# A change to a kernel

A Trainium2 kernel in Tile for eight cores. Each change is traced through the code before it is run; then its result is given, and at the end why.

## The inputs

From the reference program:

~~~python
D_MODEL = 1024
BATCH = 1
SEQ = 1024
DEPTH = 1
ATT_HEADS = 8
HEAD_DIM = 64
ATT_WIDTH = ATT_HEADS * HEAD_DIM
CONV_GROUPS = 8
CONV_WIDTH = D_MODEL - ATT_WIDTH
CONV_K = 3
FFN_CONV_K = 3
D_FF = 2816
Q_BLOCK = 128
RMS_EPS = 1e-6
IN_COLS = 3 * ATT_WIDTH + 3 * CONV_WIDTH + 2 * D_MODEL
IN_SPLITS = (ATT_WIDTH, 2 * ATT_WIDTH, 3 * ATT_WIDTH,
             3 * ATT_WIDTH + CONV_WIDTH, 3 * ATT_WIDTH + 2 * CONV_WIDTH,
             3 * ATT_WIDTH + 3 * CONV_WIDTH, 3 * ATT_WIDTH + 3 * CONV_WIDTH + D_MODEL)
kernel_name = "hybrid_stickbreak_shortconv_convffn"
_drawn_inputs = setup_float32
def setup_float32(seed: int = 0) -> dict:
    key = jax.random.key(0)
    ks = jax.random.split(key, 14)
    f32 = jnp.float32
    def nrm(k, shape, fan_in):
        return jax.random.normal(k, shape, f32) * (fan_in ** -0.5)
    def gain(k):
        return 1.0 + 0.05 * jax.random.normal(k, (DEPTH, D_MODEL), f32)
    return {
        "x": jax.random.normal(ks[0], (BATCH, SEQ, D_MODEL), f32),
        "norm_mix_pre": gain(ks[1]),
        "w_in": nrm(ks[2], (DEPTH, D_MODEL, IN_COLS), D_MODEL),
        "conv_mix_w": nrm(ks[3], (DEPTH, CONV_K, CONV_WIDTH), CONV_K),
        "w_att_branch": nrm(ks[4], (DEPTH, ATT_WIDTH, D_MODEL), ATT_WIDTH),
        "w_conv_branch": nrm(ks[5], (DEPTH, CONV_WIDTH, D_MODEL), CONV_WIDTH),
        "w_out": nrm(ks[6], (DEPTH, D_MODEL, D_MODEL), D_MODEL),
        "norm_mix_post": gain(ks[7]),
        "norm_ffn_pre": gain(ks[8]),
        "w_up": nrm(ks[9], (DEPTH, D_MODEL, 2 * D_FF), D_MODEL),
        "conv_ffn_w": nrm(ks[10], (DEPTH, FFN_CONV_K, 2 * D_FF), FFN_CONV_K),
        "w_down": nrm(ks[11], (DEPTH, D_FF, D_MODEL), D_FF),
        "norm_ffn_post": gain(ks[12]),
    }
def setup_float32(seed=0):
    import zlib
    import numpy as np
    out = dict(_drawn_inputs(seed))
    spreads = {}
    factors = {}
    for name, (base, spread) in spreads.items():
        noise = np.random.default_rng([zlib.crc32(name.encode()), seed]).standard_normal(out[name].shape)
        drawn = base * np.exp(spread * noise) if base else spread * noise
        out[name] = __import__('jax').numpy.asarray(drawn.astype(out[name].dtype))
    for name, factor in factors.items():
        out[name] = (out[name] * factor).astype(out[name].dtype)
    return out
def setup_inputs():
    return {k: jnp.asarray(v).astype(jnp.bfloat16) for k, v in setup_float32(0).items()}
~~~

## The kernel

This version passes the check below.

~~~python
import numpy as np
import concourse.bass as bass
from concourse import mybir
from concourse import masks
from concourse.libnrt import PhysicalAddress, get_dma_mask_from_physical, logical_to_physical_core_id
from concourse.replica_groups import get_hbm_peer
dt = mybir.dt
BF = dt.bfloat16
F32 = dt.float32
AF = mybir.ActivationFunctionType
ALU = mybir.AluOpType
ENG = mybir.EngineType
GROUPS = [list(range(8))]
EPS = 1e-6
NB = 66
def input_shard_spec():
    return {"conv_mix_w": (None, None, ("core_a", "core_b", "hbm")), "w_down": (None, "hbm", None)}
def overlap(ap2d, col0, n, stride, width):
    part = list(ap2d.ap)[0]
    return bass.AP(ap2d.tensor, ap2d.offset + col0, [list(part), [stride, n], [1, width]])
def kernel(tc, ins, outs):
    with tc.manual_schedule(engines={ENG.Pool, ENG.SP}):
        body(tc, ins, outs)
def body(tc, ins, outs):
    nc = tc.nc
    x, w_in, w_up, w_down = ins["x"], ins["w_in"], ins["w_up"], ins["w_down"]
    out = outs[0]
    V, S, T, G = nc.vector, nc.scalar, nc.tensor, nc.gpsimd
    pid = nc.sync.partition_id()
    maskdram = nc.inline_tensor(
        np.array([[0.0] * 2 + [1.0] * 2] + [[1.0] * 4] * 7, dtype=np.float32), name="halo_mask")
    def after(later, earlier):
        tc.add_manual_dep(
            later.ins, earlier.ins.name,
            mybir.DependencyInfo(mybir.DependencyClass.Sync, mybir.DependencyReason.DATA),
            reason="pace the weight stream")
    def behind(later, earlier):
        tc.add_manual_dep(
            later.ins, earlier.ins.name,
            mybir.DependencyInfo(mybir.DependencyClass.NoSync, mybir.DependencyReason.DATA),
            reason="issue order")
        return later
    loads = []
    def wload(o, i, lag=4):
        d = nc.sync.dma_start(out=o, in_=i)
        if len(loads) >= lag:
            after(d, loads[-lag])
        loads.append(d)
        return d
    with tc.sbuf_pool(name="keep", bufs=1) as keep, tc.sbuf_pool(name="big", bufs=1) as big, \
            tc.psum_pool(name="ps", bufs=1) as ps:
        def bank(tag, bufs, dtype=F32, cols=512):
            return ps.tile([128, cols], dtype, tag=tag, bufs=bufs, name=tag)
        mm = lambda dtype=F32, cols=512: bank("mm", 2, dtype, cols)
        cur = [0]
        def at(off, shape, dtype, name):
            n = int(np.prod(shape[1:])) * (4 if dtype == F32 else 2)
            cur[0] = off + (n + 31) // 32 * 32
            return big.tile(shape, dtype, name=name, offset=off)
        nxt = lambda shape, dtype, name: at(cur[0], shape, dtype, name)
        R0, R1, R2 = 0, 16384, 32768
        hall = [[at(R0 + 8192 * h + 4096 * q, [128, 8, 4, 64], BF, f"hall{h}{q}") for q in range(2)] for h in range(2)]
        cur[0] = R1
        wT = [nxt([128, 8, 128], BF, f"wT{i}") for i in range(5)]
        xo = nxt([128, 1024], BF, "xo")
        xn = nxt([128, 1024], BF, "xn")
        hmine = [[nxt([128, 4, 64], BF, f"hmine{h}{q}") for q in range(2)] for h in range(2)]
        cur[0] = R2
        wac = nxt([128, 8, 1024], BF, "wac")
        wo = nxt([128, 8, 1024], BF, "wo")
        wu = [nxt([128, 2, 8, 256 if j < 5 else 128], BF, f"wu{j}") for j in range(6)]
        wd = [nxt([128, 1024], BF, f"wd{j}") for j in range(11)]
        R4 = cur[0]
        qz = nxt([128, 1024], BF, "qz")
        kz = nxt([128, 1024], BF, "kz")
        vcb = nxt([128, 1024], BF, "vcb")
        vtok = nxt([128, 8, 128], BF, "vtok")
        cv = nxt([128, 1024], BF, "cv")
        cv2 = nxt([128, 1024], BF, "cv2")
        ut = nxt([128, 1026], BF, "ut")
        es = [nxt([128, 512], F32, f"e{i}") for i in range(3)]
        sps = [nxt([128, 512], BF, f"sp{i}") for i in range(3)]
        ws = [nxt([128, 512], BF, f"w{i}") for i in range(3)]
        tss = [nxt([128, 512], BF, f"ts{i}") for i in range(2)]
        ident = keep.tile([128, 128], BF, name="ident")
        onesm = keep.tile([128, 128], BF, name="onesm")
        g_postB = keep.tile([128, 8, NB], BF, name="g_postB")
        g_ffnB = keep.tile([128, 8, NB], BF, name="g_ffnB")
        pairm = keep.tile([128, 128], F32, name="pairm")
        vecs = keep.tile([128, 160], F32, name="vecs")
        epsc = keep.tile([128, 1], F32, name="epsc")
        mhalf = keep.tile([128, 1], F32, name="mhalf")
        xT = keep.tile([128, 2, 8, NB], BF, name="xT")
        x1T = keep.tile([128, 2, 8, NB], BF, name="x1T")
        h2 = [keep.tile([128, 2, 8, NB], BF, name=f"h2_{h}") for h in range(2)]
        frecv = [keep.tile([128, 512], BF, name=f"frecv{h}") for h in range(2)]
        x1tok = [keep.tile([128, 512], BF, name=f"x1tok{h}") for h in range(2)]
        g_fpost = keep.tile([128, 512], BF, name="g_fpost")
        oc = keep.tile([128, 1026], BF, name="oc")
        gs = keep.tile([128, 2, 1026], BF, name="gs")
        ocin = [keep.tile([128, 8, NB], BF, name=f"ocin{h}") for h in range(2)]
        gsin = [keep.tile([128, 2, 8, NB], BF, name=f"gsin{h}") for h in range(2)]
        ntri = keep.tile([128, 128], BF, name="ntri")
        nones = keep.tile([128, 128], BF, name="nones")
        m01 = keep.tile([128, 128], BF, name="m01")
        mneg = keep.tile([128, 128], BF, name="mneg")
        s1 = keep.tile([90, 128], BF, name="s1")
        s3 = keep.tile([3, 128], BF, name="s3")
        cmix = keep.tile([128, 3], F32, name="cmix")
        hm4 = keep.tile([4, 1], F32, name="hm4")
        xh = keep.tile([4, 1024], BF, name="xh")
        ssq = keep.tile([128, 2], F32, name="ssq")
        rstd = keep.tile([128, 1], F32, name="rstd")
        s0 = keep.tile([8, 128], BF, name="s0")
        g_pre = keep.tile([128, 8], F32, name="g_pre")
        g_post = vecs[:, 8:16]
        g_ffn = vecs[:, 16:24]
        def cw(i, c):
            o = 24 + 33 * (c // 11) + 11 * i + c % 11
            return vecs[:, o:o + 1]
        apid = S.partition_id()
        nc.sync.dma_start(out=xo[0:64, :], in_=x[0, bass.ds(pid * 64, 64), :])
        S.dma_start(out=xo[64:128, :], in_=x[0, bass.ds(apid * 64 + 512, 64), :])
        S.preload_act_table_set("natural_log_exp_and_others")
        V.memset(s3[:], 0.0)
        V.memset(s1[:], 0.0)
        g8 = lambda nm: ins[nm][0].rearrange("(a b) -> a b", b=128)
        nc.sync.dma_start(out=s0[:], in_=g8("norm_mix_pre"))
        def win(t, half, c0, n):
            src = w_in[0].rearrange("(k p) c -> p k c", p=128)
            return wload(wT[t][:, :, half: half + n], src[:, :, bass.ds(c0, n)], lag=6)
        win(0, 0, pid * 64, 64)
        win(0, 64, pid * 64 + 512, 64)
        win(1, 0, pid * 64 + 1024, 64)
        win(1, 64, pid * 64 + 1536, 64)
        pb = pid % 2
        with tc.collective(replica_groups=GROUPS, shared_outs=[t[:] for hh in hall for t in hh], sems=4, stream="h") as cc:
            masks.make_identity(nc, ident[:])
            V.memset(epsc[:], EPS)
            V.memset(mhalf[:], -0.5)
            V.memset(onesm[:], 1.0 / 1024)
            masks.make_lower_triangular(nc, ntri[:], val=-1.0, diag=True)
            G.memset(nones[:], -1.0)
            G.memset(m01[:], 1.0)
            G.affine_select(out=m01[:], in_=m01[:], pattern=[[1, 128]], compare_op=ALU.is_gt,
                            fill=0.0, base=0, channel_multiplier=-1)
            G.memset(mneg[:], 0.0)
            G.affine_select(out=mneg[:], in_=mneg[:], pattern=[[1, 128]], compare_op=ALU.is_gt,
                            fill=-1e30, base=0, channel_multiplier=-1)
            V.memset(oc[:, 0:2], 0.0)
            V.memset(ut[:, 0:2], 0.0)
            V.memset(qz[64:128, :], 0.0)
            V.memset(kz[64:128, :], 0.0)
            V.memset(vtok[:, :, 64:128], 0.0)
            V.memset(gs[:, :, 0:2], 0.0)
            pv0 = bank("av", 2, BF, 1024)
            T.transpose(pv0[:, 0:8], s0[:], ident[0:8, 0:8])
            V.tensor_copy(g_pre[:], pv0[:, 0:8])
            early = bank("P", 2)
            for _ in range(12):
                T.matmul(early[:, 0:256], kz[64:128, 0:128], kz[64:128, 0:256], start=True, stop=True)
            for h in range(2):
                R = slice(64 * h, 64 * h + 64)
                S.activation(xn[R, 0:512], xo[R, 0:512], AF.Square, accum_out=ssq[R, 0:1])
                V.scalar_tensor_tensor(xn[R, 512:1024], xo[R, 512:1024], 1.0, xo[R, 512:1024], op0=ALU.mult, op1=ALU.mult,
                                       accum_out=ssq[R, 1:2])
                V.tensor_tensor(rstd[R], ssq[R, 0:1], ssq[R, 1:2], op=ALU.add)
                S.activation(rstd[R], rstd[R], AF.Ln, bias=epsc[R], scale=1.0 / 1024)
                S.activation(rstd[R], rstd[R], AF.Exp, scale=-0.5)
                V.tensor_scalar(xn[R], xo[R], rstd[R], None, op0=ALU.mult)
                pt = mm(BF, 512)
                for k in range(8):
                    T.transpose(pt[:, k * 64:(k + 1) * 64], xn[R, k * 128:(k + 1) * 128], ident[R, R])
                for q in range(2):
                    hm = V.tensor_tensor(hmine[h][q][:], pt[:, 256 * q:256 * q + 256].rearrange("p (k t) -> p k t", t=64),
                                         g_pre[:, 4 * q:4 * q + 4].unsqueeze(2).to_broadcast([128, 4, 64]), op=ALU.mult)
                    inc = cc.remote_dma_broadcast_einops(
                        hall[h][q][:].rearrange("p r k t -> p r (k t)"), hmine[h][q][:].rearrange("p k t -> p (k t)"),
                        remote_sem=cc.sems[2 * h + q], repeat="R p f -> S p R f")
            for h in range(2):
                for q in range(2):
                    cc.wait_inc(cc.sems[2 * h + q], inc, acquire=[hall[h][q][:]])
        scratch = bank("av", 2)
        for _ in range(10):
            T.matmul(scratch[:, 0:256], hmine[0][0][:, 0:2, :].rearrange("p a b -> p (a b)"),
                     hmine[0][0][:].rearrange("p a b -> p (a b)"), start=True, stop=True)
        def small_vectors():
            pv = mm(BF, 1024)
            T.transpose(pv[:, 0:90], s1[:], ident[0:90, 0:90])
            T.transpose(pv[:, 156:159], s3[:], ident[0:3, 0:3])
            d = V.tensor_copy(vecs[:, 0:90], pv[:, 0:90])
            tc.add_manual_dep(d.ins, hm.ins.name, mybir.DependencyInfo(
                mybir.DependencyClass.NoSync, mybir.DependencyReason.DATA), reason="behind the first norm")
            V.tensor_copy(cmix[:], pv[:, 156:159])
            V.tensor_copy(g_postB[:], g_post.unsqueeze(2).to_broadcast([128, 8, NB]))
            V.tensor_copy(g_ffnB[:], g_ffn.unsqueeze(2).to_broadcast([128, 8, NB]))
        d = win(2, 0, pid * 64 + 2048, 64)
        after(d, hm)
        win(2, 64, pid * 64 + 2560, 64)
        win(3, 0, pid * 128 + 3072, 128)
        win(4, 0, pid * 128 + 4096, 128)
        gpid = G.partition_id()
        gpb = gpid % 2
        G.dma_start(out=s3[:, 64:128], in_=ins["conv_mix_w"][0, :, :])
        G.dma_start(out=xh[0:2, :], in_=x[0, bass.ds((gpid * 64 + 1022) % 1024, 2), :])
        G.dma_start(out=xh[2:4, :], in_=x[0, bass.ds(gpid * 64 + 510, 2), :])
        G.dma_start(out=hm4[:], in_=maskdram[bass.ds(gpid, 1), :].rearrange("a b -> b a"))
        G.dma_start(out=s1[8:16, :], in_=g8("norm_mix_post"))
        G.dma_start(out=s1[16:24, :], in_=g8("norm_ffn_pre"))
        cfw = ins["conv_ffn_w"][0].rearrange("i (c b) -> i c b", b=128)
        for part in range(2):
            for i in range(3):
                c0 = 24 + 33 * part + 11 * i
                G.dma_start(out=s1[c0:c0 + 11, :], in_=cfw[i, bass.ds(gpb * 11 + 22 * part, 11), :])
        for r in range(0, 8, 2):
            wload(wac[0:64, r:r + 2, :], ins["w_att_branch"][0].rearrange("(r c) n -> c r n", c=64)[:, r:r + 2, :])
            wload(wac[64:128, r:r + 2, :], ins["w_conv_branch"][0].rearrange("(r c) n -> c r n", c=64)[:, r:r + 2, :])
        for b in range(2):
            wload(g_fpost[64 * b:64 * b + 64, :],
                  ins["norm_ffn_post"][0:1, 512 * b:512 * b + 512].to_broadcast([64, 512]))
        for k in range(8):
            wload(wo[:, k, :], ins["w_out"][0].rearrange("(k p) n -> p k n", p=128)[:, k, :])
        upv = w_up[0].rearrange("(k p) c -> p k c", p=128)
        for j in range(6):
            n = 256 if j < 5 else 128
            for part in range(2):
                for kk in range(0, 8, 4):
                    wload(wu[j][:, part, kk:kk + 4], upv[:, kk:kk + 4, bass.ds(pb * 1408 + 2816 * part + 256 * j, n)])
        for j in range(11):
            wload(wd[j][:], w_down[0, 128 * j:128 * (j + 1), :])
        def proj(t, h, first=None, between=None):
            p = mm()
            for k in range(8):
                if k == 4 and between is not None:
                    first = between()
                m = T.matmul(p[:].rearrange("p (r t) -> p r t", t=64), wT[t][:, k, :], hall[h][k // 4][:, :, k % 4, :],
                             start=(k == 0), stop=(k == 7))
                if first is not None:
                    behind(m, first)
            return p, m
        cnt = {"e": 0, "sp": 0, "w": 0, "ts": 0}
        def rot(lst, key):
            cnt[key] += 1
            return lst[(cnt[key] - 1) % len(lst)]
        def gate(gi, h, *order):
            p, last = proj(3 + gi, h, *order)
            e = rot(es, "e")
            V.tensor_scalar(e[:], p[:], -80.0, None, op0=ALU.max)
            S.activation(e[:], e[:], AF.Exp, scale=-1.0)
            S.activation(e[:], e[:], AF.Ln, bias=1.0)
            S.activation(gs[:, gi, 2 + 512 * h: 514 + 512 * h], e[:], AF.Exp, scale=-1.0)
            return last
        def exchange(name, heads=None, gates=None):
            bufs = ([ocin[heads][:]] if heads is not None else []) + ([gsin[gates][:]] if gates is not None else [])
            with tc.collective(replica_groups=GROUPS, shared_outs=bufs, sems=1, stream=name) as cc:
                waits = []
                if heads is not None:
                    inc = cc.remote_dma_broadcast_einops(
                        ocin[heads][:], overlap(oc[:], 512 * heads, 8, 64, NB),
                        remote_sem=cc.sems[0], rearrange="R p S f -> S p R f")
                    waits.append((cc.sems[0], inc, ocin[heads]))
                if gates is not None:
                    inc = 0
                    for gi in range(2):
                        inc += cc.remote_dma_broadcast_einops(
                            gsin[gates][:, gi], overlap(gs[:, gi], 512 * gates, 8, 64, NB),
                            remote_sem=cc.sems[0], rearrange="R p S f -> S p R f")
                    waits.append((cc.sems[0], inc, gsin[gates]))
                for sem, inc, buf in waits:
                    cc.wait_inc(sem, inc, acquire=[buf[:]])
        L, H = slice(0, 64), slice(64, 128)
        def qkv(h):
            t0 = 512 * h
            c = slice(t0, t0 + 512)
            p, _ = proj(0, h)
            S.mul(qz[L, c], p[L, :], 0.125)
            (S.copy if h == 0 else V.tensor_copy)(kz[L, c], p[H, :])
            p, _ = proj(1, h)
            V.tensor_copy(vcb[:, c], p[:])
            pvt = mm(BF, 512)
            for j in range(4):
                T.transpose(pvt[:, j * 64:(j + 1) * 64], vcb[L, t0 + 128 * j: t0 + 128 * (j + 1)], ident[0:64, 0:64])
            V.tensor_copy(vtok[:, 4 * h:4 * h + 4, 0:64], pvt[:, 0:256].rearrange("p (j d) -> p j d", d=64))
        def run(gen, value=None):
            try:
                gen.send(value)
                while True:
                    next(gen)
            except StopIteration:
                pass
        last_exp = [None]
        rs_set, rs_ops, gelus = [], [], []
        def table_set(name, *earlier):
            d = S.preload_act_table_set(name)
            for e in earlier:
                behind(d, e)
            return d
        def attention(h):
            t0 = 512 * h
            top = 4 * h + 3
            av = bank("av", 2)
            prev = None
            for i in range(top, -1, -1):
                c0 = max(0, 128 * (i - 4 * h))
                diag = i >= 4 * h
                n = 512 - c0
                cs = slice(c0, 512)
                ki = kz[:, 128 * i:128 * (i + 1)]
                qi = qz[:, t0 + c0: t0 + 512]
                z = bank("z", 2)
                T.matmul(z[:, cs], ki, qi, start=True, stop=True)
                e = rot(es, "e")
                S.activation(e[:, cs], z[:, cs], AF.Exp)
                S.activation(e[:, cs], e[:, cs], AF.Ln, bias=1.0)
                sp = rot(sps, "sp")
                V.scalar_tensor_tensor(sp[:, cs], e[:, cs], 40.0, z[:, cs], op0=ALU.min, op1=ALU.max)
                if diag:
                    V.tensor_tensor(sp[:, c0:c0 + 128], sp[:, c0:c0 + 128], m01[:], op=ALU.mult)
                P = bank("P", 2)
                T.matmul(P[:, cs], ki, qi, start=True, stop=False)
                if diag:
                    T.matmul(P[:, c0:c0 + 128], ident[:], mneg[:], start=False, stop=False)
                if prev is not None:
                    pc = max(0, 128 * (i + 1 - 4 * h))
                    T.matmul(P[:, pc:512], nones[:], prev[:, pc:512], start=False, stop=False)
                T.matmul(P[:, cs], ntri[:], sp[:, cs], start=False, stop=True)
                w = rot(ws, "w")
                last_exp[0] = S.activation(w[:, cs], P[:, cs], AF.Exp)
                vi = vtok[:, i, :]
                if diag:
                    T.matmul(av[:, c0:c0 + 128], vi, w[:, c0:c0 + 128], start=(i == top), stop=False)
                    if n > 128:
                        T.matmul(av[:, c0 + 128:512], vi, w[:, c0 + 128:512], start=False, stop=(i == 0))
                else:
                    T.matmul(av[:], vi, w[:], start=False, stop=(i == 0))
                if i > 0:
                    if prev is None:
                        prev = sp
                    else:
                        nt = rot(tss, "ts")
                        pc = max(0, 128 * (i + 1 - 4 * h))
                        V.tensor_tensor(nt[:, pc:512], prev[:, pc:512], sp[:, pc:512], op=ALU.add)
                        if pc > c0:
                            V.tensor_copy(nt[:, c0:pc], sp[:, c0:pc])
                        prev = nt
            V.tensor_copy(oc[0:64, 2 + t0:2 + t0 + 512], av[0:64, :])
        def conv(h):
            t0 = 512 * h
            p, _ = proj(2, h)
            c = cv[H, t0:t0 + 512]
            S.copy(c, p[0:64, :])
            V.tensor_tensor(ut[H, 2 + t0:514 + t0], p[H, :], c, op=ALU.mult)
            c1, c2_ = cv[H, t0:t0 + 512], cv2[H, 0:512]
            V.tensor_scalar(c1, ut[H, t0:t0 + 512], cmix[H, 0:1], None, op0=ALU.mult)
            V.tensor_scalar(c2_, ut[H, t0 + 1:t0 + 513], cmix[H, 1:2], None, op0=ALU.mult)
            c3 = cv2[H, 512:1024]
            V.tensor_scalar(c3, ut[H, t0 + 2:t0 + 514], cmix[H, 2:3], None, op0=ALU.mult)
            G.tensor_tensor(c1, c1, c2_, op=ALU.add)
            G.tensor_tensor(c1, c1, c3, op=ALU.add)
            G.tensor_tensor(oc[H, 2 + t0:514 + t0], c1, vcb[H, t0:t0 + 512], op=ALU.mult)
        def residual():
            behind(V.tensor_scalar(xh[:], xh[:], hm4[:], None, op0=ALU.mult), last_exp[0])
            pr = mm(BF, 1024)
            for k in range(8):
                T.transpose(pr[:, k * 128:(k + 1) * 128], xo[:, k * 128:(k + 1) * 128], ident[:])
            V.tensor_copy(xT[:, :, :, 2:NB], pr[:].rearrange("p (k h t) -> p h k t", h=2, t=64))
            pr2 = bank("av", 2, BF, 1024)
            for k in range(8):
                T.transpose(pr2[:, k * 4:(k + 1) * 4], xh[:, k * 128:(k + 1) * 128], ident[0:4, 0:4])
            V.tensor_copy(xT[:, :, :, 0:2], pr2[:, 0:32].rearrange("p (k h t) -> p h k t", h=2, t=2))
        def pow_rsqrt(ms):
            v = keep.tile([128, 1], F32, name="pv", tag="pv", bufs=2)
            V.tensor_scalar(v[:], ms, EPS, None, op0=ALU.add)
            y = keep.tile([128, 1], F32, name="py", tag="py", bufs=2)
            G.tensor_tensor(y[:], v[:], mhalf[:], op=ALU.pow)
            return y[:]
        def rsqrt(ms, n, scale=1.0):
            r = keep.tile([128, NB], F32, name="r", tag="r", bufs=4)[:, 0:n]
            ln = S.activation(r, ms, AF.Ln, bias=epsc[:], scale=scale)
            if rs_set:
                behind(ln, rs_set[-1])
            rs_ops.append(S.activation(r, r, AF.Exp, scale=-0.5))
            return r
        def mid(h):
            mg = keep.tile([128, 8, NB], BF, name=f"mg{h}")
            for b in range(2):
                ya, yc = bank("z", 2), bank("P", 2)
                for c in range(4):
                    ct = 4 * b + c
                    for r in range(8):
                        T.matmul(ya[:, c * NB:(c + 1) * NB], wac[0:64, r, ct * 128:(ct + 1) * 128], ocin[h][0:64, r, :],
                                 start=(r == 0), stop=(r == 7))
                        last = T.matmul(yc[:, c * NB:(c + 1) * NB], wac[64:128, r, ct * 128:(ct + 1) * 128], ocin[h][64:128, r, :],
                                 start=(r == 0), stop=(r == 7))
                v3 = lambda p: p[:, 0:4 * NB].rearrange("p (c t) -> p c t", t=NB)
                t1 = keep.tile([128, 4, NB], BF, name="t1", tag="t1", bufs=2)
                t2 = keep.tile([128, 4, NB], BF, name="t2", tag="t2", bufs=2)
                for gi, (t, y) in enumerate(((t1, ya), (t2, yc))):
                    V.tensor_tensor(t[:], v3(y), gsin[h][:, gi, 4 * b:4 * b + 4, :], op=ALU.mult)
                V.tensor_tensor(mg[:, 4 * b:4 * b + 4, :], t1[:], t2[:], op=ALU.add)
            yield last
            ms = bank("av", 2)
            m2 = [bank("z", 2), bank("P", 2)]
            for kb in range(2):
                for b in range(2):
                    for c in range(4):
                        ct = 4 * b + c
                        for k in range(4 * kb, 4 * kb + 4):
                            last = T.matmul(m2[b][:, c * NB:(c + 1) * NB], wo[:, k, ct * 128:(ct + 1) * 128], mg[:, k, :],
                                     start=(k == 0 and c == 0), stop=(k == 7 and c == 3))
            yield last
            m2g = keep.tile([128, 8, NB], F32, name="m2g", tag="m2g", bufs=1)
            for b in range(2):
                sq = keep.tile([128, 4 * NB], BF, name="sq", tag="sq", bufs=2)
                S.activation(sq[:], m2[b][:, 0:4 * NB], AF.Square)
                V.tensor_tensor(m2g[:, 4 * b:4 * b + 4, :], m2[b][:, 0:4 * NB].rearrange("p (c t) -> p c t", t=NB),
                                g_postB[:, 4 * b:4 * b + 4, :], op=ALU.mult)
                for c in range(4):
                    ms_last = T.matmul(ms[:, 0:NB], onesm[:], sq[:, c * NB:(c + 1) * NB],
                             start=(b == 0 and c == 0), stop=(b == 1 and c == 3))
            r1 = rsqrt(ms[:, 0:NB], NB)
            ms2 = bank("av", 2)
            x1h = x1T[:, h]
            sqs = []
            for b in range(2):
                a = keep.tile([128, 4, NB], BF, name="aa", tag="aa", bufs=2)
                cs = slice(4 * b, 4 * b + 4)
                V.tensor_tensor(a[:], m2g[:, cs, :], r1.unsqueeze(1).to_broadcast([128, 4, NB]), op=ALU.mult)
                V.tensor_tensor(x1h[:, cs, :], a[:], xT[:, h, cs, :], op=ALU.add)
                sq = keep.tile([128, 4, NB], BF, name="sq", tag="sq", bufs=2)
                S.activation(sq[:], x1h[:, cs, :], AF.Square)
                sqs.append(sq)
            first = yield ms_last
            for b in range(2):
                for c in range(4):
                    m = T.matmul(ms2[:, 0:NB], onesm[:], sqs[b][:, c, :],
                                 start=(b == 0 and c == 0), stop=(b == 1 and c == 3))
                    if first is not None:
                        behind(m, first)
            r2 = rsqrt(ms2[:, 0:NB], NB)
            hg = keep.tile([128, 8, NB], BF, name="hg", tag="hg", bufs=1)
            V.tensor_tensor(hg[:], x1h, g_ffnB[:], op=ALU.mult)
            V.tensor_tensor(h2[h][:, 0], hg[:], r2.unsqueeze(1).to_broadcast([128, 8, NB]), op=ALU.mult)
        def to_pair(dst, src, name, **hint):
            with tc.collective(replica_groups=GROUPS, shared_outs=[dst], sems=1, stream=name) as cc:
                for arm in tc.SwitchCoreId([ENG.Pool], n=128):
                    peer = get_hbm_peer(arm.pa)
                    cc.remote_dma(dst, src, remote_sem=cc.sems[0], pid=peer.peer_pid,
                                  routing_id=peer.peer_routing_id, dma_engine_mask=peer.peer_dma_mask)
                cc.wait_inc(cc.sems[0], 16, acquire=[dst], **hint)
        qkv(0)
        attention(0)
        qkv(1)
        small_vectors()
        conv(0)
        exchange("o0", heads=0)
        attention(1)
        gate(0, 0)
        gate(1, 0)
        exchange("g0", gates=0)
        conv(1)
        exchange("o1", heads=1)
        behind(V.tensor_tensor(pairm[:, 0:64], ident[:, 0:64], ident[:, 64:128], op=ALU.add), last_exp[0])
        V.tensor_scalar(pairm[:, 64:128], pairm[:, 0:64], 1.0 / 1024, None, op0=ALU.mult)
        V.tensor_copy(pairm[:, 0:64], pairm[:, 64:128])
        m0 = mid(0)
        def halfway():
            residual()
            return next(m0)
        gate(0, 1, next(m0), halfway)
        last_gate = gate(1, 1, None, lambda: next(m0))
        exchange("g1", gates=1)
        run(m0, last_gate)
        to_pair(h2[0][:, 1], h2[0][:, 0], "h2a")
        run(mid(1))
        to_pair(h2[1][:, 1], h2[1][:, 0], "h2b")
        gelu_set = table_set("gelu_apprx_tanh_and_others", last_exp[0], *rs_ops)
        cur[0] = R4
        pT = [nxt([128, 11, 2, 64], BF, f"pT{h}") for h in range(2)]
        t0s = [nxt([128, 2, 64], F32, f"t0_{i}") for i in range(22)]
        gls = [nxt([128, 2, 64], BF, f"gl{i}") for i in range(4)]
        yos = [nxt([128, 512], BF, f"yo{h}") for h in range(2)]
        yts = [nxt([128, 512], F32, f"yt{h}") for h in range(2)]
        fsend = [nxt([128, 512], BF, f"fsend{h}") for h in range(2)]
        fj = nxt([128, 512], BF, "fj")
        yall = [[at(R0 + 8192 * h + 4096 * g, [128, 4, 512], BF, f"yall{h}{g}") for g in range(2)] for h in range(2)]
        for h in range(2):
            for g in range(2):
                G.memset(yall[h][g][:], 0.0)
        tags = [("mm", 2), ("z", 2), ("P", 2)]
        c2 = {"u": 0, "t": 0, "g": 0}
        def up(j, h):
            tag, bufs = tags[c2["u"] % 3]
            c2["u"] += 1
            p = bank(tag, bufs)
            ts = []
            for part in (1, 0):
                u = p[:, part * 2 * NB: (part + 1) * 2 * NB].rearrange("p (s t) -> p s t", t=NB)
                for k in range(8):
                    T.matmul(u, wu[j // 2][:, part, k, (j % 2) * 128:(j % 2) * 128 + 128],
                             h2[h][:, :, k, :], start=(k == 0), stop=(k == 7))
            for part in (1, 0):
                ct = 11 * part + j
                u = p[:, part * 2 * NB: (part + 1) * 2 * NB].rearrange("p (s t) -> p s t", t=NB)
                t0 = t0s[c2["t"] % 22][:]
                c2["t"] += 1
                S.activation(t0, u[:, :, 0:64], AF.Copy, scale=cw(0, ct))
                V.scalar_tensor_tensor(t0, u[:, :, 1:65], cw(1, ct), t0, op0=ALU.mult, op1=ALU.add)
                V.scalar_tensor_tensor(t0, u[:, :, 2:66], cw(2, ct), t0, op0=ALU.mult, op1=ALU.add)
                ts.append(t0)
            gl = gls[c2["g"] % 4][:]
            c2["g"] += 1
            gelus.append(behind(S.activation(gl, ts[0], AF.Gelu_apprx_tanh), gelu_set))
            V.tensor_tensor(pT[h][:, j], gl, ts[1], op=ALU.mult)
        def tokens(h):
            px = mm(BF, 512)
            for k in range(8):
                b = k // 4
                T.transpose(px[64 * b:64 * b + 64, 128 * (k % 4):128 * (k % 4) + 128], x1T[:, h, k, 2:NB], ident[:])
            V.tensor_copy(x1tok[h][:], px[:])
        def down(h):
            fp, f = bank("av", 2), bank("av", 2)
            def part(slot, js):
                for j in js:
                    for b in range(2):
                        T.matmul((f, fp)[slot][64 * b:64 * b + 64, :], pT[h][:, j, slot], wd[j][:, 512 * b:512 * (b + 1)],
                                 start=(j == 0), stop=(j == 10 and slot == 1))
                    yield
            cutat = 11 if h == 0 else 8
            yield from part(1, range(cutat))
            if h == 1:
                yield from part(0, range(cutat))
                yield from part(1, range(cutat, 11))
            sent = S.copy(fsend[h][:], fp[:])
            to_pair(frecv[h][:], fsend[h][:], f"f{h}", expected_ns=1500)
            if h == 1:
                for d in write(0, 1):
                    after(d, sent)
            yield from part(0, range(11) if h == 0 else range(cutat, 11))
            T.matmul(f[:], ident[:], frecv[h][:], start=False, stop=True)
            fs = keep.tile([128, 1], F32, name=f"fs{h}")
            S.activation(fj[:], f[:], AF.Square, accum_out=fs[:])
            V.tensor_tensor(yts[h][:], f[:], g_fpost[:], op=ALU.mult)
            pm = mm()
            T.matmul(pm[:, 0:1], pairm[:], fs[:], start=True, stop=True)
            fr = rsqrt(pm[:, 0:1], 1) if h == 1 else pow_rsqrt(pm[:, 0:1])
            V.scalar_tensor_tensor(yos[h][:], yts[h][:], fr, x1tok[h][:], op0=ALU.mult, op1=ALU.add)
        def send(h):
            with tc.collective(replica_groups=GROUPS, shared_outs=[yall[h][0][:], yall[h][1][:]], sems=2,
                               stream=f"y{h}") as cc:
                for arm in tc.SwitchCoreId([ENG.Pool], n=128):
                    r = arm.logical % 8
                    dst = logical_to_physical_core_id(arm.logical - r, arm.node_id_4)
                    pa = PhysicalAddress.from_phys(dst, node_id=arm.node_id_4)
                    cc.remote_dma(yall[h][r // 4][:, r % 4, :], yos[h][:], remote_sem=cc.sems[r // 4], pid=pa.pnc,
                                  routing_id=pa.rid, dma_engine_mask=get_dma_mask_from_physical(int(arm), dst))
                    if r == 0:
                        for g in range(2):
                            n = sum(get_dma_mask_from_physical(
                                logical_to_physical_core_id(arm.logical + 4 * g + q, arm.node_id_4), dst).bit_count()
                                for q in range(4))
                            cc.wait_inc(cc.sems[g], n, acquire=[yall[h][g][:]], expected_ns=1500)
        def write(h, g):
            ds = []
            for b in range(2):
                o = out[0, 512 * h + 256 * g:512 * h + 256 * g + 256, 512 * b:512 * (b + 1)].rearrange(
                    "(r t) c -> t r c", t=64)
                ds.append(nc.sync.dma_start(out=o, in_=yall[h][g][64 * b:64 * b + 64, :, :]))
            return ds
        for j in range(11):
            up(j, 0)
        def tail0():
            tokens(0)
            yield from down(0)
            send(0)
            write(0, 0)
        t0 = tail0()
        for j in range(11):
            up(j, 1)
            for _ in range(3):
                next(t0, None)
        run(t0)
        rs_set.append(table_set("natural_log_exp_and_others", *gelus))
        tokens(1)
        run(down(1))
        send(1)
        write(1, 0)
        write(1, 1)
~~~

## The check

Each version is built for the chip and then run in the instruction-level simulator with its race detector on. The run must end, and the outputs must be finite and agree with the reference within bounds. A version can fail by a data race, a semaphore race, a deadlock, NaN or inf, wrong values, a read of memory that it has not written, or a refusal by the build. The simulator fills memory that was never written with NaN and refuses most reads of bytes that still belong to an earlier tile. Tile gives a tile its slot at its first write; tiles of one tag take their slots in the order in which the code first writes them, while other ready work may be reordered; a deadlock over slots is found when the kernel is built. The race detector takes semaphore waits and drains, with what follows from them, as order. Queue order serves between TensorE's matmuls and transposes, except in the row-tile case below; on another engine it does not order a compute instruction's write after an earlier compute instruction's read, whatever the distance. It also counts as data races, when nothing orders them, two engines on one PSUM bank and 32-partition quadrant, reads included; two matmuls from different row tiles of one tiling mode into one bank and quadrant; and two Pool instructions in which different Q7 cores both read or both write the same 16 partitions, the cores being counted from each operand's start partition. A wait on an engine's compute instruction covers its earlier compute instructions. Most reads of SBUF or PSUM bytes last written under another tensor's name are refused, padding included.

## Change 1, to the kernel above

~~~diff
--- before.py
+++ after.py
@@ -244,12 +244,15 @@
             return lst[(cnt[key] - 1) % len(lst)]
         def gate(gi, h, *order):
             p, last = proj(3 + gi, h, *order)
-            e = rot(es, "e")
-            V.tensor_scalar(e[:], p[:], -80.0, None, op0=ALU.max)
-            S.activation(e[:], e[:], AF.Exp, scale=-1.0)
-            S.activation(e[:], e[:], AF.Ln, bias=1.0)
-            S.activation(gs[:, gi, 2 + 512 * h: 514 + 512 * h], e[:], AF.Exp, scale=-1.0)
-            return last
+            def finish(earlier=None):
+                e = rot(es, "e")
+                V.tensor_scalar(e[:], p[:], -80.0, None, op0=ALU.max)
+                a = S.activation(e[:], e[:], AF.Exp, scale=-1.0)
+                if earlier is not None:
+                    behind(a, earlier)
+                S.activation(e[:], e[:], AF.Ln, bias=1.0)
+                S.activation(gs[:, gi, 2 + 512 * h: 514 + 512 * h], e[:], AF.Exp, scale=-1.0)
+            return last, finish
         def exchange(name, heads=None, gates=None):
             bufs = ([ocin[heads][:]] if heads is not None else []) + ([gsin[gates][:]] if gates is not None else [])
             with tc.collective(replica_groups=GROUPS, shared_outs=bufs, sems=1, stream=name) as cc:
@@ -392,13 +395,13 @@
                                  start=(r == 0), stop=(r == 7))
                         last = T.matmul(yc[:, c * NB:(c + 1) * NB], wac[64:128, r, ct * 128:(ct + 1) * 128], ocin[h][64:128, r, :],
                                  start=(r == 0), stop=(r == 7))
+                yield last
                 v3 = lambda p: p[:, 0:4 * NB].rearrange("p (c t) -> p c t", t=NB)
                 t1 = keep.tile([128, 4, NB], BF, name="t1", tag="t1", bufs=2)
                 t2 = keep.tile([128, 4, NB], BF, name="t2", tag="t2", bufs=2)
                 for gi, (t, y) in enumerate(((t1, ya), (t2, yc))):
                     V.tensor_tensor(t[:], v3(y), gsin[h][:, gi, 4 * b:4 * b + 4, :], op=ALU.mult)
                 V.tensor_tensor(mg[:, 4 * b:4 * b + 4, :], t1[:], t2[:], op=ALU.add)
-            yield last
             ms = bank("av", 2)
             m2 = [bank("z", 2), bank("P", 2)]
             for kb in range(2):
@@ -455,24 +458,27 @@
         conv(0)
         exchange("o0", heads=0)
         attention(1)
-        gate(0, 0)
-        gate(1, 0)
+        for gi in range(2):
+            gate(gi, 0)[1]()
         exchange("g0", gates=0)
         conv(1)
         exchange("o1", heads=1)
         behind(V.tensor_tensor(pairm[:, 0:64], ident[:, 0:64], ident[:, 64:128], op=ALU.add), last_exp[0])
         V.tensor_scalar(pairm[:, 64:128], pairm[:, 0:64], 1.0 / 1024, None, op0=ALU.mult)
         V.tensor_copy(pairm[:, 0:64], pairm[:, 64:128])
-        m0 = mid(0)
+        m0, m1 = mid(0), mid(1)
+        next(m0)
         def halfway():
             residual()
             return next(m0)
-        gate(0, 1, next(m0), halfway)
-        last_gate = gate(1, 1, None, lambda: next(m0))
+        _, fin0 = gate(0, 1, next(m0), lambda: next(m0))
+        _, fin1 = gate(1, 1, None, halfway)
+        run(m0, next(m1))
+        to_pair(h2[0][:, 1], h2[0][:, 0], "h2a")
+        fin0(rs_ops[-1])
+        fin1(rs_ops[-1])
         exchange("g1", gates=1)
-        run(m0, last_gate)
-        to_pair(h2[0][:, 1], h2[0][:, 0], "h2a")
-        run(mid(1))
+        run(m1)
         to_pair(h2[1][:, 1], h2[1][:, 0], "h2b")
         gelu_set = table_set("gelu_apprx_tanh_and_others", last_exp[0], *rs_ops)
         cur[0] = R4
~~~

### Trace

1. Hunks in order.
 - `gate` keeps `p` (tag `mm`, 2 bufs) unread and returns `(last, finish)`. `finish` takes a slot of `es`, reads `p` on VectorE, and runs Exp, Ln, Exp on ScalarE into `gs`. A NoSync edge on the first Exp is optional.
 - In `mid`, `yield last` moves inside the `b` loop, so four yields replace three.
 - The caller starts m1 early and moves `residual()` to gate(1,1). It also puts `to_pair(... "h2a")` before both finishes and before `exchange("g1")`.
 - Tags touched include `mm`, `z`, `P`, `av`, `sq`, `t1` and `t2`.

2. Generator positions, by hand.
 - m0: the bare `next(m0)` reaches yield 1 (b=0 branch matmuls).
 - The argument `next(m0)` in gate(0,1) reaches yield 2 (b=0 products, b=1 matmuls).
 - `lambda: next(m0)` at k=4 reaches yield 3 (b=1 products, 64 `wo` matmuls).
 - `halfway` at k=4 of gate(1,1) reaches yield 4, `first = yield ms_last`.
 - `run(m0, next(m1))` evaluates `next(m1)` first (m1 yield 1), then sends that matmul into `first`. The send lands on the one yield that takes a value.
 - m1: `run(m1)` sends None into yield 1, which discards it. Then `next` passes 2, 3 and 4, and `first` is None, which the `if` tolerates. No StopIteration escapes.

3. Callers of `gate`. `gate(gi, 0)[1]()` calls finish with None, so no edge is added. `_, fin0` and `_, fin1` unpack pairs, and `last_gate` has no remaining use. `order` is `(None, halfway)` for the second, which matches `first, between`.

4. Is anything read before its writer is traced?
 - `xT` is read by `V.tensor_tensor(x1h[:, cs, :], a[:], xT[:, h, cs, :])`, which lies between yields 3 and 4. `halfway` calls `residual()` before that `next(m0)`, so the write of both halves of `xT` comes first.
 - m0's products read `gsin[0]`, after `exchange("g0")`.
 - m1 yield 1 reads only `ocin[1]`, after `exchange("o1")`. Its first `gsin[1]` read is in `run(m1)`, after `exchange("g1")`.
 - `exchange("g1")` is traced after fin0 and fin1 have written `gs[:, gi, 514:1026]`. Its windows start at column 512, and columns 512 and 513 come from the h=0 gates.
 All reads follow their writers.

5. Tag `mm` has two slots. First writes in order are: conv(1)'s p, gate(0,1)'s p0, gate(1,1)'s p1, residual's pr, then `up`. p0 and p1 are both open when pr is written at k=4 of gate(1,1), so pr needs p0's slot. That slot is released only after `V.tensor_scalar(e[:], p[:], -80.0 ...)` in fin0, which is traced after the whole of m0. But m0 needs `xT`, which needs pr. Is this a cycle?

6. Follow fin0's tensor_scalar. It needs p0 complete and its `e` free.
 - p0's k=4..7 matmuls are behind the last `wo` matmul. That needs `mg` of m0, hence `ocin[0]`, `gsin[0]` and z and P slots. None needs pr.
 - `e`: counts before it are 4 + 8 + 2 = 14, so fin0 takes `es[14 % 3]` = es[2]. That was last used by the twelfth entry, attention(1)'s final block, and fin1 takes es[0], last used by gate(0,0). Those are finished work.
 - `behind(a, earlier)` binds the Exp, not the tensor_scalar.
 - `tc.manual_schedule(engines={ENG.Pool, ENG.SP})` fixes only Pool and SP order. VectorE work may move ahead of its traced place, so the tensor_scalar can be placed before pr's transposes.
 The chain is p0, tensor_scalar, release, pr, xT, x1T. It does not return to itself.

7. p1: its k=0..3 need conv(1)'s slot or the other freed one. Its k=4..7 are behind `ms_last`, which needs the squares of m2, not pr. Its reader, fin1's tensor_scalar, is likewise free of the rs edge. `up` later takes slots after these.

8. Edge `fin0(rs_ops[-1])`: at that point rs_ops holds m0's r1 and r2 exps, so the gate Exp is behind r2's. r2 needs ms2, whose matmuls are behind m1's b=0 last matmul. That needs `ocin[1]`, from `exchange("o1")`, fed by attention(1) and conv(1). None waits on the gate's Exp or on `gsin[1]`. Both ends are on ScalarE, and no ring forms.

9. Tags `z` and `P`: writes in order are m0 b0, m0 b1, m0 m2, m1 b0, m1 b1, m1 m2. m2[0] needs m0 b0's slot, freed by its product with `gsin[0]`. m1 b0 takes m0 b1's slot, freed by the b=1 product. m1 b0 then stays open until `gsin[1]` arrives, but m0 needs no further z or P bank, so that hold does not block g1. m1 b1 takes m0 m2's slot, freed by the Square and the m2g product.

10. Tag `av`: `ms` is requested at tile() before residual's pr2, but its first write comes after pr2's transposes. Order is attention(1)'s av, pr2, ms, ms2. pr2 is freed by the copy to xT, and ms2 can take it. pr2 waits on `xh`, behind `last_exp[0]`, already traced. Different tag from pr, so ms does not wait for pr. No knot.

11. SBUF rotation: `sq` has two bufs, both held by m0's `sqs` until the ms2 matmuls. Those now follow m1's b=0 matmuls, which use no `sq`. m1's t1, t2, m2g and sq are first written in `run(m1)`, after m0's.

12. Races in PSUM. The branch matmuls use rows 0-63 into ya and rows 64-127 into yc, in separate banks. Each reuse follows a ScalarE or VectorE read whose release the next writer waits on. An open p0 or p1 group is interleaved with matmuls only in other banks, so a `start=True` elsewhere does not clear its bits; the Trainium skill's PSUM page limits that clearing to the bank and quadrants written.

13. Pool order is now o1, h2a, g1, h2b on all cores. h2a's send needs m0 finished, which needs o1 but no part of g1, so no peer waits for something queued behind the wait. How the collective picks physical semaphores for named streams is not printed. Each collective here has its own sems and its full wait inside.

14. Table sets: the h=1 gate exps feed g1, then m1's products, then m1's rsqrt ops. `gelu_set` is behind all `rs_ops`, so it cannot move ahead of those exps. All earlier functions stay in the log-exp set.

15. Values: the arithmetic of gate, mid and residual is unchanged, and only order moves. No new operand type or memory appears.

16. Weighing: the riskiest new access is pr taking p0's bank before p0's traced reader. It is closed by the edge sitting on `a = S.activation(...)` and not on the tensor_scalar, with VectorE outside the manual schedule. Remaining doubt is whether the scheduler accepts that slot order and the swapped collectives. A pass is the forecast, with deadlock as the next likeliest result.

Verdict before the run: it passes the check (chance of passing: 83 in 100).

### Result

The version passed the check.

## Why change 1 passed

A near version read memory that it had not written, or went out of bounds:

~~~text
concourse.bass_interp.WorkerFailure: Worker process crashed during simulation: 1 (exit code 1), 2 (exit code 1), 3 (exit code 1), 5 (exit code 1), 7 (exit code 1)
Worker 1 raised RuntimeError: Attempt to read data for sbuf tensor gsin1_181 (id: 80) accessed memory that's uninitialized
(The other workers' errors are in this exception's `raised`, and on stderr.)
~~~

From that version to this one:

~~~diff
--- before.py
+++ after.py
@@ -396,4 +396,5 @@
                         last = T.matmul(yc[:, c * NB:(c + 1) * NB], wac[64:128, r, ct * 128:(ct + 1) * 128], ocin[h][64:128, r, :],
                                  start=(r == 0), stop=(r == 7))
+                yield last
                 v3 = lambda p: p[:, 0:4 * NB].rearrange("p (c t) -> p c t", t=NB)
                 t1 = keep.tile([128, 4, NB], BF, name="t1", tag="t1", bufs=2)
@@ -402,5 +403,4 @@
                     V.tensor_tensor(t[:], v3(y), gsin[h][:, gi, 4 * b:4 * b + 4, :], op=ALU.mult)
                 V.tensor_tensor(mg[:, 4 * b:4 * b + 4, :], t1[:], t2[:], op=ALU.add)
-                yield last
             ms = bank("av", 2)
             m2 = [bank("z", 2), bank("P", 2)]
~~~

The easiest break is in `run(m0, next(m1))`, which starts the second half before `exchange("g1", gates=1)` is traced. Up to its first stop, the only exchanged buffer m1 may read is `ocin[1]`, whose `exchange("o1", heads=1)` is already traced. The in-loop `yield last`, placed before `v3`, keeps it so: `next(m1)` traces just the b=0 branch matmuls, and the product with `gsin[h][:, gi, 4 * b:4 * b + 4, :]` first appears in `run(m1)`, after g1.

The near version put that yield after the line writing `mg`. There `next(m1)` also traced the b=0 products, reading `gsin[1]` before any traced write. Its message says so: `gsin1_181` "accessed memory that's uninitialized". `cc.wait_inc` executes nothing by default: it makes this core's later reads and writes of the buffers in `acquire=` wait for the count. A read traced before the collective is therefore not held, and it finds whatever the buffer contains.

The slot chain also holds. `pr` takes p0's `mm` slot, whose release needs only fin0's `V.tensor_scalar`. The edge to `rs_ops[-1]` sits on the following Exp, and that `tensor_scalar` does not need `xT`. The run shows that this build accepts the order. The simulator pass does not show timing or behaviour on a chip (not run).

The trace in hindsight. The forecast was right. Step 4 decided it: "m1 yield 1 reads only `ocin[1]`", with the first `gsin[1]` read after g1, exactly what the near version broke. Steps 5 and 6 close the slot question; recounted, the uses of `es` before fin0 are 4 + 8 + 2 = 14, giving es[2]. Step 16 ranked the `pr` slot as riskiest, whereas the near run failed at the read step 4 had closed. The result settles step 16's doubts about the slot order and the swapped collectives in this build. Step 13 rested in part on the unprinted choice of physical semaphores.

To carry over. When a generator's yield moves, or a second generator is started earlier, list for every resume the buffers read up to the next yield. Check that each one's writer, here the exchange filling `gsin[1]`, is already traced at that point.
